# A change to a kernel

A Trainium2 kernel in raw Bass. Each change is traced through the code before it is run; then its result is given, and at the end why.

## The inputs

From the reference program:

~~~python
D_MODEL = 1024
BATCH = 1
SEQ = 1024
DEPTH = 2
DEC_BATCH = 8
DEC_SEQ = 4
PAST_LEN = 1024
PAGE_SIZE = 128
N_A = max(1, DEPTH // 2)
N_B = DEPTH - N_A
A_KDIM = 128
A_HEADS = D_MODEL // A_KDIM
A_VDIM = D_MODEL // A_HEADS
A_HK = A_HEADS * A_KDIM
A_HV = A_HEADS * A_VDIM
HGRN_CHUNK = 64
SB_HEAD_DIM = 64
SB_HEADS = D_MODEL // SB_HEAD_DIM
SB_HD = SB_HEADS * SB_HEAD_DIM
SB_BLOCK = 128
SB_BIAS_INIT = -6.0
D_FF = ((8 * D_MODEL // 3 + 255) // 256) * 256
PLE_DIM = 256
EPS = 1e-6
kernel_name = "yoco_hgrn2_stickbreaking_step"
_drawn_inputs = setup_inputs
def setup_inputs(seed: int = 0) -> dict:
    key = jax.random.key(seed)
    ks = jax.random.split(key, 32)
    n_pages = PAST_LEN // PAGE_SIZE
    n_used = DEC_BATCH * n_pages
    n_pool = n_used + n_used // 4
    f32 = jnp.float32
    def nrm(k, shape, scale=1.0):
        return jax.random.normal(k, shape, f32) * scale
    def gain(k, shape):
        return 1.0 + 0.02 * jax.random.normal(k, shape, f32)
    perm = jax.random.permutation(ks[0], n_pool).astype(jnp.int32)
    page_table = perm[:n_used].reshape(DEC_BATCH, n_pages)
    return {
        "x_prompt": nrm(ks[1], (BATCH, SEQ, D_MODEL)),
        "x_sample": nrm(ks[2], (DEC_BATCH, DEC_SEQ, D_MODEL)),
        "p_prompt": nrm(ks[3], (DEPTH, BATCH, SEQ, PLE_DIM)),
        "p_sample": nrm(ks[4], (DEPTH, DEC_BATCH, DEC_SEQ, PLE_DIM)),
        "state_hgrn": nrm(ks[5], (N_A, DEC_BATCH, A_HEADS, A_KDIM, A_VDIM), 0.3),
        "cache_k": nrm(ks[6], (n_pool, PAGE_SIZE, SB_HEADS, SB_HEAD_DIM)),
        "cache_v": nrm(ks[7], (n_pool, PAGE_SIZE, SB_HEADS, SB_HEAD_DIM)),
        "page_table": page_table,
        "a_lb": nrm(ks[8], (N_A + 1, A_HK), 0.1),
        "w_a_in": nrm(ks[9], (N_A, D_MODEL, 2 * A_HK + 2 * A_HV), D_MODEL ** -0.5),
        "g_a_onorm": gain(ks[10], (N_A, A_HV)),
        "w_a_o": nrm(ks[11], (N_A, A_HV, D_MODEL), A_HV ** -0.5),
        "g_kv": gain(ks[12], (D_MODEL,)),
        "w_kv": nrm(ks[13], (D_MODEL, 2 * SB_HD), D_MODEL ** -0.5),
        "w_b_q": nrm(ks[14], (N_B, D_MODEL, SB_HD), D_MODEL ** -0.5),
        "w_b_o": nrm(ks[15], (N_B, SB_HD, D_MODEL), SB_HD ** -0.5),
        "sb_bias": SB_BIAS_INIT + nrm(ks[24], (N_B, SB_HEADS), 0.1),
        "g_mix": gain(ks[16], (DEPTH, D_MODEL)),
        "g_ffn": gain(ks[17], (DEPTH, D_MODEL)),
        "w_ffn_in": nrm(ks[18], (DEPTH, D_MODEL, 2 * D_FF), D_MODEL ** -0.5),
        "w_ffn_out": nrm(ks[19], (DEPTH, D_FF, D_MODEL), D_FF ** -0.5),
        "g_ple": gain(ks[20], (DEPTH, D_MODEL)),
        "w_ple_in": nrm(ks[21], (DEPTH, PLE_DIM, D_MODEL), PLE_DIM ** -0.5),
        "w_ple_gate": nrm(ks[22], (DEPTH, D_MODEL, D_MODEL), D_MODEL ** -0.5),
        "g_final": gain(ks[23], (D_MODEL,)),
    }
def setup_inputs(seed=0):
    import zlib
    import numpy as np
    out = dict(_drawn_inputs(seed))
    spreads = {}
    factors = {'g_a_onorm': 5.338,
     'g_kv': 8.235,
     'sb_bias': 64.0,
     'g_mix': 2.714,
     'g_ffn': 3.393,
     'g_ple': 64.0,
     'g_final': 8.468,
     'w_b_q': 8.0,
     'w_b_o': 8.0}
    for name, (base, spread) in spreads.items():
        noise = np.random.default_rng([zlib.crc32(name.encode()), seed]).standard_normal(out[name].shape)
        drawn = base * np.exp(spread * noise) if base else spread * noise
        out[name] = __import__('jax').numpy.asarray(drawn.astype(out[name].dtype))
    for name, factor in factors.items():
        out[name] = (out[name] * factor).astype(out[name].dtype)
    return out
~~~

## The kernel

This version passes the check below. Parts that the changes do not touch are left out, as marked.

~~~python
from contextlib import ExitStack, contextmanager
from dataclasses import dataclass
import numpy as np
import concourse.bass as bass
from concourse import mybir
F32 = mybir.dt.float32
F32R = mybir.dt.float32r
BF16 = mybir.dt.bfloat16
I32 = mybir.dt.int32
ALU = mybir.AluOpType
ACT = mybir.ActivationFunctionType
AX_X = mybir.AxisListType.X
P = 128
D = 1024
KT = D // P
TP = 1024
NB, QS = 8, 4
TS = NB * QS
T = TP + TS
G = 3
GW = T // G
# ... lines 22 to 26 left out
HEADS_B = 16
PAIRS = HEADS_B // 2
HD = 64
# ... lines 30 to 41 left out
RING = 6
# ... lines 43 to 50 left out
N_O = 8
BEFORE = N_A + E_F + N_P + N_KV + N_Q
NSLAB = N_A + N_F + N_P + N_KV + N_Q + N_O + N_F + N_P
CHUNK = 512
PAGES = 4
LANES = 2
# ... lines 57 to 70 left out
    steps, units = [], {}
# ... lines 72 to 84 left out
        at = 16 * group + (0, 4, 8, 12)[phase]
# ... lines 86 to 88 left out
ATT, HALF_AFTER = attention_steps()
NATT = len(ATT)
ORDINAL = {i: n for n, i in enumerate(i for i, s in enumerate(ATT) if not s.sample)}
PROMPT = [i for i, s in enumerate(ATT) if not s.sample]
PER_PAIR = len(PROMPT) // PAIRS
SLOTS = NATT + 5
SAMPLED = {i: n for n, i in enumerate(i for i, s in enumerate(ATT) if s.sample)}
# ... lines 96 to 108 stand in the diff
    i = slot - 3
    if 0 <= i < NATT and not ATT[i].sample and ATT[i].last and ATT[i].query % 2:
# ... lines 111 to 140 left out
    def up(self, k=1):
        self.n += k
        return self.n + self.off
    def at(self):
        return self.n + self.off
@contextmanager
def looped(i, reps, **counts):
    for c, k in counts.values():
        c.off = i * k
    start = {n: c.n for n, (c, k) in counts.items()}
    yield
    for n, (c, k) in counts.items():
        assert c.n - start[n] == k, (n, c.n - start[n], k)
        c.n = start[n] + k * reps
        c.off = 0
# ... lines 156 to 160 left out
def wait(eng, sem, value):
    if isinstance(value, int) and value <= 0:
        return
    eng.wait_ge(sem, value)
def yoco_step(nc, wstream, xT, pT, state, kT_cache, v_cache, table, lbT, gains, g_on, sb_bias, bias_rows,
              yT, st_prompt, st_sample, kT_out, vT_out):
    with ExitStack() as ctx:
        def sb(name, shape, dt=F32):
            return ctx.enter_context(nc.sbuf_tensor(name, shape, dt))
        def sem(name):
            return ctx.enter_context(nc.semaphore(name))
        h_scratch = nc.dram_tensor("h_scratch", [P, KT, T], F32, kind="Internal").ap()
        qT_scratch = nc.dram_tensor("qT_scratch", [D, T], F32, kind="Internal").ap()
        psum = ctx.enter_context(nc.psum_tensor("psum", [P, 8, 512], F32))
        bank = [psum[:, i, :] for i in range(8)]
        h = sb("h", [P, KT, T])
        xh = sb("xh", [P, KT, T], F32R)
        xl_at = -(-nc.sbuf_base // 32) * 32
        xl = sb("xl", [P, KT, T], F32R)
# ... lines 180 to 220 left out
        sx_sum = sem("sx_sum")
# ... lines 222 to 231 left out
        unit_done = sem("unit_done")
        unit_free = sem("unit_free")
# ... lines 234 to 285 left out
        k_hi_done = sem("k_hi_done")
        kq_split = sem("kq_split")
# ... lines 288 to 294 stand in the diff
        z_done = sem("z_done")
        new_scores = sem("new_scores")
# ... lines 297 to 303 left out
        copied = sem("copied")
        av_done = sem("av_done")
        o_raw = sem("o_raw")
        o_hi = sem("o_hi")
        o_lo = sem("o_lo")
# ... lines 309 to 319 left out
        S = w.take(TILES_A, P)
# ... lines 321 to 330 left out
        w.at = 7184
# ... lines 332 to 340 left out
        w.at = -(-w.at // 8) * 8
# ... lines 342 to 344 left out
        w.at = WORK - PK * T - KT * GW
        both = w.take(KT * GW)
# ... lines 347 to 349 left out
        stage = both[:, 0:2 * T].rearrange("p (s t) -> p s t", s=2)
# ... lines 351 to 357 left out
        weights = w.take(LANES, CHUNK)
        remains = [w.take(LANES, CHUNK + 1) for _ in range(3)]
        dv = w.take(TP)
        w.at = 3 * LANES * CHUNK + 3 * LANES * (CHUNK + 1)
# ... lines 362 to 378 left out
        qs = sb("qs", [P, PAIRS, TS])
# ... lines 380 to 398 left out
        def cols(g):
            return slice(g * GW, (g + 1) * GW)
        def flat(ap):
            return ap.bitcast(F32)
        X1, GG, X2, X3, X4, GU = (bank[i][:, 0:GW] for i in (3, 4, 5, 0, 1, 2))
        DOWN = (bank[6][:, 0:GW], bank[7][:, 0:GW], X3, X4, GU)
        S1, S2, S3, S4 = range(4)
        def s_block(s, part, k):
            if s == S4:
                return (xh, xl)[part][:, k, cols(1)]
            return sx[:, s, part, k, :]
# ... lines 410 to 413 left out
        class Banks:
            def __init__(self):
                self.ring = G
            def next(self):
                self.ring += 1
                return bank[(self.ring - 1) % RING]
# ... lines 420 to 429 left out
        def split_order(late):
            first = [(g, k) for g in range(G - 1) for k in range(KT - late)]
# ... lines 432 to 437 left out
        def _(sp):
# ... lines 439 to 487 left out
            def load_rows(src, j):
                n = loads.up()
                sp.dma_start(raw[:, (n - 1) % 2, :], src[j * P:(j + 1) * P, 0:TP]).then_inc(kqv_in[(n - 1) % 2], 16)
            def load_unit(u):
                wait(sp, half_used, LANES * (u - 1))
                group, n = divmod(u, 16)
                src = kT_cache if n < 8 else v_cache
                sample, half = (n % 4, 1 - n // 4) if n < 8 else ((n - 8) // 2, n % 2)
# ... lines 496 to 505 left out
            for dst, src in ((kn, kT_out), (vnT, vT_out)):
                sp.dma_start(dst[:, :, :], src.rearrange("(j p) t -> p j t", p=P)[:, :, TP:T]).then_inc(kv_new, 16)
# ... lines 508 to 510 left out
            load_rows(qT_scratch, 0)
            sp.wait_ge(kq_split, 1)
            load_rows(vT_out, 0)
            sp.wait_ge(h_away, 16)
            sp.wait_ge(tb_in, 16)
            load_unit(0)
# ... lines 517 to 523 stand in the diff
                    sp.wait_ge(kq_split, 2 * j + 2)
                    load_rows(kT_out, j + 1)
                    sp.wait_ge(dv_done, j + 1)
                    load_rows(qT_scratch, j + 1)
# ... lines 528 to 532 left out
            sp.wait_ge(kq_split, 2 * PAIRS)
            load_slab(0)
            sp.wait_ge(dv_done, PAIRS)
# ... lines 536 to 552 left out
        def _(pool):
            own = Count()
            def did(ins):
                ins.then_inc(s_const, 1)
                pool.wait_ge(s_const, own.up())
# ... lines 558 to 582 left out
            def split(slot, place=None):
                i = ring.up()
                wait(pool, w_used, i - 1 if not isinstance(i, int) or i > 2 else 0)
                place = slot if place is None else place
                parts(slot, wh[:, place, :], wl[:, place, :])
            def split_pairs(pairs):
                with pool.Fori(0, pairs) as i, looped(i, pairs, n=(n, 2), ring=(ring, 2), made=(made, 2)):
                    split(0)
                    split(1)
# ... lines 592 to 627 left out
            def split_rounds():
                for i in turns(pool, ROUNDS, 1, n=(n, 4), ring=(ring, 20), made=(made, 20), downs=(downs, 2),
                               tees=(tees, 8)):
                    e = ring.at()
                    first = isinstance(i, int)
# ... lines 633 to 691 left out
            def split_rows(n, hi, lo):
# ... lines 693 to 697 left out
                nc.gpsimd.tensor_tensor(lo, raw[:, item % 2, :], flat(hi), ALU.subtract).then_inc(kq_split, 1)
            def split_pair(j):
                if j == 0:
                    pool.wait_ge(w_used, BEFORE - KT)
                elif j == 1:
                    pool.wait_ge(unit_done, U_Q)
                else:
                    pool.wait_ge(z_done, LANES * PER_PAIR * (j - 1))
                split_rows(2 * j, wh[:, j % 2, :], wl[:, j % 2, :])
                split_rows(2 * j + 1, ah[:, j % 2, 0:TP], al[:, j % 2, 0:TP])
            def value_steps(j):
                item = 3 * j + 2
                pool.wait_ge(kqv_in[item % 2], 16 * (item // 2 + 1))
                if j:
                    pool.wait_ge(turned, TURN["values", j - 1] + 1)
                v = raw[:, item % 2, :]
                nc.gpsimd.tensor_copy(dv[:, 0:1], v[:, 0:1])
                nc.gpsimd.tensor_tensor(dv[:, 1:TP], v[:, 1:TP], v[:, 0:TP - 1], ALU.subtract).then_inc(dv_done, 1)
            split_pair(0)
            value_steps(0)
            for j in range(PAIRS):
                if j + 1 < PAIRS:
                    split_pair(j + 1)
# ... lines 721 to 733 stand in the diff
            split_gates(U_F1)
        @block.scalar
        def _(act):
            own, sqs, nsums = Count(), Count(), Count()
            units = Count()
            def did(ins):
                ins.then_inc(aself, 1)
                act.wait_ge(aself, own.up())
# ... lines 742 to 748 left out
            def cast_x(gi, g, k):
                nc.scalar.activation(xh[:, k, cols(g)], h[:, k, cols(g)], ACT.Copy,
                                     scale=gain[:, gi, k:k + 1]).then_inc(xh_done, 1)
            def square(g, places=sq):
                i = sqs.up()
                wait(act, ssq_done, i - 2)
# ... lines 755 to 847 left out
            sums, copies, ones_in = Count(), Count(), Count()
            def s_input(gi, s, k):
                nc.scalar.activation(s_sum(s, k), h[:, k, cols(1)], ACT.Copy, scale=gain[:, gi, k:k + 1]).then_inc(sx_in, 1)
            def s_inputs(gi, k):
# ... lines 852 to 866 stand in the diff
            def silu(g):
                nc.scalar.activation(gate_s[:, cols(g)], gate_s[:, cols(g)], ACT.Silu).then_inc(gate_act, 1)
# ... lines 869 to 883 left out
            def ffn(gi, ready):
                norm(gi, ready)
                gate_groups(ACT.Silu)
                act.wait_ge(ssq_done, sqs.at())
# ... lines 888 to 901 stand in the diff
                    first_copied()
                    strassen(1, units.at())
# ... lines 904 to 912 left out
            def ple_start(gi, layer, first, ready):
                act.dma_start(praw, pT[bass.ds(layer, 1), :, :, :].rearrange("o p k t -> (o p) k t")).then_inc(p_in, 16)
                act.wait_ge(unit_free, first)
# ... lines 916 to 1015 left out
            def gates_of(i, e):
                s = ATT[i]
                if e == 0 and i >= 3:
                    act.wait_ge(turned, TURN["weights", i - 3] + 1)
# ... lines 1020 to 1022 left out
                if not s.sample:
                    act.wait_ge(z_done, LANES * ORDINAL[i] + e + 1)
                    head = 2 * s.pair + e
                    minus = nbias[:, head:head + 1]
                else:
                    if s.part == 2:
                        act.wait_ge(new_scores, LANES * s.group + e + 1)
                    else:
                        act.wait_ge(half_used, LANES * (16 * s.group + (3 if s.part == 1 else 7)) + e + 1)
# ... lines 1032 to 1034 left out
                if s.sample:
                    nc.scalar.activation(weights[:, e, 0:s.width], z, ACT.Sigmoid, bias=plus).then_inc(ps_done, 1)
            def copy_turned(event):
                kind, n = event
                act.wait_ge(turned, TURN[event] + 1)
                if kind == "new values":
                    out, src = vn.rearrange("p (a b) -> p a b", a=2), psum[0:TS, 3:5, :]
                elif kind == "values":
                    if n >= 2:
                        act.wait_ge(av_done, PER_PAIR * (n - 1))
                    out, src = v8[:, n % 2, :].rearrange("p (a b) -> p a b", a=2), psum[:, 3:5, :]
                elif kind == "weights" and not ATT[n].sample:
                    o = ORDINAL[n]
                    wait(act, av_done, o - 1)
                    out, src = wT[:, o % 2, :, 0:ATT[n].width], psum[:, 3:5, 0:ATT[n].width]
                    nc.scalar.activation(out, src, ACT.Copy, scale=-1.0, bias=1.0).then_inc(copied, 1)
                    return
                elif kind == "weights" and ATT[n].part == 2:
                    out, src = nT[0:TS, :, :], psum[0:TS, 3:5, 0:P]
                else:
                    half = ATT[n].part
                    out = sT[:, FULL * half:FULL * half + FULL, :, :].rearrange("p c e r -> p e c r")
                    src = psum[:, 3:5, :].rearrange("p e (c r) -> p e c r", c=FULL)
                nc.scalar.activation(out, src, ACT.Copy).then_inc(copied, 1)
            copy_turned(TURNS[0])
            act.wait_ge(stg_out[0], 16 * STORES)
            act.wait_ge(stg_out[1], 16 * STORES)
            for slot in range(SLOTS):
# ... lines 1063 to 1069 stand in the diff
                    for e in range(LANES):
                        for half in range(2):
                            at, src = sample_out(event[1], e, half)
                            last = nc.scalar.activation(by_sample(xh[at]), src, ACT.Copy)
                    last.then_inc(copied, 1)
                if slot < NATT:
                    gates_of(slot, 1)
                i = attended(slot)
                if i is not None:
                    n = PAIRS // 2 * ATT[i].pair + ATT[i].query // 2
                    act.wait_ge(av_done, ORDINAL[i] + 1)
                    wait(act, o_lo, n)
# ... lines 1082 to 1087 stand in the diff
                    for e in range(LANES):
                        nc.scalar.activation(o_rows[:, e, :], bank[6 + e], ACT.Copy).then_inc(os_copied, 1)
# ... lines 1090 to 1097 left out
        def _(dve):
            own, units = Count(), Count()
            xhs, sqs, rst = Count(), Count(), Count()
            def did(ins):
                ins.then_inc(dself, 1)
                dve.wait_ge(dself, own.up())
            scaled = [False]
            banks = Banks()
# ... lines 1106 to 1109 left out
            def evac(dst, ringed=True):
                for g in range(G):
                    dve.wait_ge(unit_done, units.up())
                    rms_known(g)
                    b = banks.next() if ringed else bank[(units.n - 1) % G]
                    nc.vector.tensor_tensor(dst[:, cols(g)], b[:, 0:GW], rstd[:, cols(g)], ALU.mult)\
                        .then_inc(unit_free, 1)
            def add_unit(n, g, ringed=True):
                dve.wait_ge(unit_done, units.up())
                b = banks.next() if ringed else bank[(units.n - 1) % G]
                nc.vector.tensor_tensor(h[:, n, cols(g)], h[:, n, cols(g)], b[:, 0:GW], ALU.add)\
                    .then_inc(unit_free, 1)
            def add_to_h(n, ringed=True):
                for g in range(G):
                    add_unit(n, g, ringed)
            def rest_of_x(gi, g, k):
                dve.wait_ge(xh_done, xhs.up())
                nc.vector.scalar_tensor_tensor(xl[:, k, cols(g)], h[:, k, cols(g)], gain[:, gi, k:k + 1],
                                               flat(xh[:, k, cols(g)]), ALU.mult, ALU.subtract)\
                    .then_inc(x_ready, 1)
            def sum_of_squares(g, places=sq, sums=ssq):
# ... lines 1131 to 1135 left out
                nc.vector.tensor_tensor(sums[:, g, :], s[:, 0, :], s[:, 1, :], ALU.add).then_inc(ssq_done, 1)
# ... lines 1137 to 1154 left out
            def projected(dst, g):
                dve.wait_ge(unit_done, units.up())
# ... lines 1157 to 1159 left out
            def keep_up(hd, point):
                for kind, i in fills(hd)[point]:
# ... lines 1162 to 1164 left out
                    if i == 0:
                        wait(dve, on_done, hd)
# ... lines 1167 to 1325 left out
            def up_and_split(buf):
                for g in range(G):
                    dve.wait_ge(unit_done, units.up())
# ... lines 1329 to 1339 left out
            e_in, sums, blocks, m1s, ones_in = Count(), Count(), Count(), Count(), Count()
            def s_rest(s, k):
                dve.wait_ge(sx_hi, blocks.up())
                nc.vector.tensor_tensor(s_block(s, 1, k), s_sum(s, k), flat(s_block(s, 0, k)), ALU.subtract).then_inc(sx_done, 1)
            def s_blocks(gi, ks):
                for k in ks:
                    low, high = gain[:, gi, k:k + 1], gain[:, gi, k + 4:k + 5]
                    s1, s2, s3 = (s_sum(s, k) for s in (S1, S2, S3))
                    dve.wait_ge(sx_in, e_in.up(2))
                    nc.vector.scalar_tensor_tensor(s1, h[:, k + 4, cols(1)], high, s1, ALU.mult, ALU.add).then_inc(sx_sum, 1)
                    dve.wait_ge(sx_sum, sums.up())
                    nc.vector.scalar_tensor_tensor(s2, h[:, k, cols(0)], low, s1, ALU.mult, ALU.subtract).then_inc(sx_sum, 1)
# ... lines 1352 to 1365 stand in the diff
                evacuated()
                dve.wait_ge(m1_copied, m1s.up())
                nc.vector.tensor_tensor(u2, u2, X2, ALU.add).then_inc(unit_free, 1)
# ... lines 1369 to 1377 left out
            def strassen(buf):
                dve.wait_ge(unit_free, units.at())
                evacuated()
                nc.vector.tensor_tensor(u3, u2, X3, ALU.add).then_inc(unit_free, 1)
                dve.wait_ge(unit_free, units.at())
                evacuated()
                nc.vector.tensor_tensor(up_s[:, cols(1)], u3, X4, ALU.add).then_inc(unit_free, 1)
# ... lines 1385 to 1390 left out
                nc.vector.tensor_tensor(gate_s[:, cols(1)], u2, X3, ALU.add).then_inc(unit_free, 1)
# ... lines 1392 to 1398 left out
                nc.vector.tensor_tensor(up_s[:, cols(0)], u2, X4, ALU.add).then_inc(unit_free, 1)
# ... lines 1400 to 1407 left out
            def add_down(first):
                for u in range(KT * G):
# ... lines 1410 to 1419 stand in the diff
                s_blocks(gi, (0, 1))
                evac(gate_s)
                s_blocks(gi, (2, 3))
                up_and_split(1)
                for i in turns(dve, ROUNDS, 1, un=(units, 40), ga=(gates, 6), hi=(his, 6), ms=(m1s, 2),
# ... lines 1425 to 1448 left out
            def p_rest():
                dve.wait_ge(a_hi, his.up())
                nc.vector.tensor_tensor(al[:, :, :], praw, flat(ah[:, :, :]), ALU.subtract).then_inc(a_ready, 1)
            def gate_evac(n, g):
                dve.wait_ge(unit_done, units.up())
                nc.vector.tensor_tensor(gate_rows[n % 2][:, cols(g)], banks.next()[:, 0:GW], rstd[:, cols(g)], ALU.mult)\
                    .then_inc(unit_free, 1)
            def gated(n, g):
                row = gate_rows[n % 2][:, cols(g)]
                dve.wait_ge(gate_act, gates.up())
                dve.wait_ge(unit_done, units.up())
                did(nc.vector.tensor_tensor(row, row, banks.next()[:, 0:GW], ALU.mult))
                nc.vector.tensor_tensor(h[:, n, cols(g)], h[:, n, cols(g)], row, ALU.add).then_inc(unit_free, 1)
            def first_gates():
                for g in range(G):
                    dve.wait_ge(unit_done, units.up())
# ... lines 1465 to 1525 left out
            def staged_tile(s, scale, next_gi=None):
                t = tiles.up()
                for g in range(G):
                    dve.wait_ge(unit_done, units.up())
                    rms_known(g)
                    if g == 0:
                        wait(dve, stg_out[s], ((tiles.n - 1) // 2) * 16 + tiles.off * 8)
                    nc.vector.scalar_tensor_tensor(stage[:, s, cols(g)], banks.next()[:, 0:GW], scale,
                                                   rstd[:, cols(g)], ALU.mult, ALU.mult).then_inc(unit_free, 1)
                    if next_gi is not None:
                        for k in range(KT):
                            rest_of_x(next_gi, g, k)
            def stage_tiles(scale, next_gi=None):
                for i in turns(dve, KT // 2 - 1, 1, un=(units, 2 * G), ti=(tiles, 2)):
                    for s in range(2):
                        staged_tile(s, scale)
                staged_tile(0, scale)
                staged_tile(1, scale, next_gi)
            ffn(G_PLE0, G_FFN0)
# ... lines 1545 to 1551 stand in the diff
            dve.wait_ge(kv_new, 48)
            nc.vector.tensor_scalar(nbias, biasB[:, :], -1.0, None, ALU.mult)
            nc.vector.tensor_scalar(nsbias, sbias, -1.0, None, ALU.mult)
            def query_blocks(group):
                for half in range(2):
                    r = slice(half * HD, (half + 1) * HD)
                    for b in range(4):
                        at = 8 * b + QS * half
# ... lines 1560 to 1566 stand in the diff
                    i, s = slot, ATT[slot]
                    r = remain(i)
                    lo = CHUNK - s.width
                    if not s.first:
                        dve.wait_ge(a_done, LANES * i)
                        if s.sample and s.part == 2:
# ... lines 1573 to 1581 left out
                    for e in range(LANES):
                        dve.wait_ge(s_ready, LANES * i + e + 1)
                        keep = r[:, e, lo:CHUNK][:, ::-1]
                        nc.vector.tensor_tensor_scan(keep, keep, keep, 1.0 if s.first else before[:, e, :],
                                                     ALU.mult, ALU.bypass).then_inc(scan_done if s.sample else a_done, 1)
# ... lines 1587 to 1598 left out
                for event in transposed_in(slot):
                    if event[0] == "outputs":
                        dve.wait_ge(copied, TURN[event] + 1)
                        for e in range(LANES):
                            for half in range(2):
                                at, src = sample_out(event[1], e, half)
                                last = nc.vector.tensor_tensor(by_sample(xl[at]), src, by_sample(flat(xh[at])), ALU.subtract)
                        last.then_inc(so_done, 1)
            for n in range(KT - 1):
                dve.wait_ge(h_back[n], 16)
                add_to_h(n)
            dve.wait_ge(h_back[KT - 1], 16)
            for g in range(G):
                add_unit(KT - 1, g)
                for k in range(KT):
                    rest_of_x(G_FFN1, g, k)
# ... lines 1615 to 1618 left out
        def _(pe):
            slabs, units, xs, norms = Count(), Count(), Count(), Count()
            mm = nc.tensor.matmul
            def slab():
                pe.wait_ge(w_ready, slabs.up() + packs[0])
                fresh[0] = True
                return (slabs.n - 1) % 2
            fresh, packs = [False], [0]
            banks = Banks()
            def unit_start(ringed):
                wait(pe, unit_free, units.up() - (RING if ringed else G))
            def exact(out, slot, tile, mh, ml, first, last, resumed=False):
                ws = slice(tile * P, (tile + 1) * P)
                ins = mm(out, wh[:, slot, ws], mh, start=first, stop=False, skip_group_check=resumed)
                if fresh[0]:
                    ins.then_inc(w_used, 1)
                    fresh[0] = False
                mm(out, wh[:, slot, ws], ml, start=False, stop=False, skip_group_check=resumed)
                return mm(out, wl[:, slot, ws], mh, start=False, stop=last, skip_group_check=resumed)
            def product_x(ringed=True, order=None, sums=False):
                slot = slab()
                for g in range(G):
                    unit_start(ringed)
                    b = banks.next() if ringed else bank[(units.n - 1) % G]
                    for k in range(KT):
                        if order is not None:
                            pe.wait_ge(x_ready, xs.at() + order.index((g, k)) + 1)
                        last = exact(b[:, 0:GW], slot, k, xh[:, k, cols(g)], xl[:, k, cols(g)], k == 0, k == KT - 1)
                    last.then_inc(unit_done, 1)
                    if sums:
                        square_sum(g)
                if order is not None:
                    xs.up(G * KT)
# ... lines 1652 to 1675 left out
            at_slab = [0]
# ... lines 1677 to 1754 left out
            def outputs(hd):
# ... lines 1756 to 1814 left out
            def first_units(slot):
# ... lines 1816 to 1822 left out
                for n, g, b in held:
                    exact(b[:, 0:GW], slot, 2 * n + 1, ah[:, 1, cols(g)], al[:, 1, cols(g)], False, True)\
                        .then_inc(unit_done, 1)
            def pair(last):
# ... lines 1827 to 1842 left out
            def part():
                pe.wait_ge(w_ready, slabs.up() + packs[0])
# ... lines 1845 to 1854 left out
            def blocks_done(n):
                pe.wait_ge(sx_done, 16 * layers.at() - 16 + n)
            def strassen_start(first=False):
                before = units.at()
                part()
                pe.wait_ge(unit_free, before - 4)
                four(X1, 0, x_block(0, 0), True, True).then_inc(m1_done, 1)
                pe.wait_ge(unit_free, before - 3)
# ... lines 1863 to 1869 stand in the diff
                before = units.at()
                part()
                pe.wait_ge(unit_free, gu)
# ... lines 1873 to 1878 stand in the diff
                four(X4, 0, block_of(S1), True, True).then_inc(unit_done, 1)
                part()
                pe.wait_ge(m1_copied, firsts.up())
                four(X1, 1, x_block(1, 0), False, True, True).then_inc(unit_done, 1)
                four(GG, 1, x_block(1, 2), False, True).then_inc(unit_done, 1)
                part()
                pe.wait_ge(unit_free, before + 1)
                four(X3, 2, x_block(1, 1), False, True, True).then_inc(unit_done, 1)
# ... lines 1887 to 1890 left out
                four(X4, 3, block_of(S4), False, True, True).then_inc(unit_done, 1)
                four(GU, 3, x_block(1, 2), False, True).then_inc(unit_done, 1)
                units.up(7)
            def down_pair():
# ... lines 1895 to 1903 left out
                for u in range(5):
                    g = u % G
                    exact(DOWN[u], 1, u // G * 2 + 1, ah[:, 1, cols(g)], al[:, 1, cols(g)], False, True)                        .then_inc(unit_done, 1)
                for u in range(5, KT * G):
# ... lines 1908 to 1913 left out
                    exact(DOWN[u % 5], place, tile + 1, ah[:, 1, cols(g)], al[:, 1, cols(g)], False, True)                        .then_inc(unit_done, 1)
                units.up(KT * G)
            def ffn():
# ... lines 1917 to 1921 left out
                for i in turns(pe, ROUNDS, 1, sl=(slabs, 20), un=(units, 40), ar=(ars, 6), fi=(firsts, 2)):
                    first = isinstance(i, int)
# ... lines 1924 to 1932 left out
            def p_products(n, ready):
                pe.wait_ge(w_ready, ready)
                for g in range(G):
# ... lines 1936 to 1943 left out
                    last.then_inc(unit_done, 1)
            def ple():
                parts = ars.up()
                first = slabs.at() + packs[0]
                for i, (kind, n) in enumerate(gate_slabs()):
                    if kind == "gate":
                        product_x(True, whole if n == 0 else None, n == 1)
                        continue
                    if n == 0:
# ... lines 1953 to 1958 stand in the diff
                rounds = n // 2 - 1
                with pe.Fori(0, rounds) as i, looped(i, rounds, sl=(slabs, 2), un=(units, 6)):
                    product_x()
                    product_x()
            ffn()
            ple()
            products(16, late, True)
            products(KT, whole)
            assert units.n == U_Q and slabs.n + packs[0] == BEFORE
            def turned_over(event):
                kind, n = event
                wait(pe, copied, TURN[event])
                if TURN[event] and TURNS[TURN[event] - 1][0] == "outputs":
                    pe.wait_ge(so_done, TURNS[TURN[event] - 1][1] + 1)
                if kind == "new values":
                    for j in range(PAIRS):
                        last = tr(bank[3 + j // 4][0:TS, j % 4 * P:(j % 4 + 1) * P], vnT[:, j, :], ident[:, :])
                elif kind == "values":
                    pe.wait_ge(dv_done, n + 1)
                    for c in range(KT):
                        last = tr(bank[3 + c // 4][:, c % 4 * P:(c % 4 + 1) * P], dv[:, c * P:(c + 1) * P], ident[:, :])
                elif kind == "weights":
                    for e in range(LANES):
                        pe.wait_ge(a_done, LANES * n + e + 1)
                        rows = min(P, ATT[n].width)
                        w = weights[:, e, :] if ATT[n].sample else remain(n)[:, e, CHUNK - ATT[n].width:CHUNK]
                        for c in range(-(-ATT[n].width // P)):
                            last = tr(bank[3 + e][0:rows, c * P:(c + 1) * P], w[:, c * P:c * P + rows], ident[:, :])
                else:
                    pe.wait_ge(os_copied, LANES * (n + 1))
                    for e in range(LANES):
                        for b in range(4):
                            last = tr(bank[3 + e][:, b * P:(b + 1) * P], o_rows[:, e, b * P:(b + 1) * P], ident[:, :])
                last.then_inc(turned, 1)
            def prompt_scores(i):
                s = ATT[i]
                o = ORDINAL[i]
                if o % PER_PAIR == 0:
                    pe.wait_ge(kq_split, 2 * s.pair + 2)
# ... lines 1998 to 2034 left out
            def page_values(u, e):
# ... lines 2036 to 2038 left out
                if n == 0:
                    pe.wait_ge(ps_done, LANES * SAMPLED[PART_STEP[group, 0]] + e + 1)
                    pe.wait_ge(copied, TURN["weights", PART_STEP[group, 0]] + 1)
# ... lines 2042 to 2053 left out
            def prompt_values(i):
                s, o = ATT[i], ORDINAL[i]
                pe.wait_ge(copied, TURN["weights", i] + 1)
                if s.first and s.query % 2 == 0:
                    wait(pe, o_raw, PAIRS // 2 * s.pair + s.query // 2)
# ... lines 2059 to 2071 left out
            for slot in range(SLOTS):
                if slot < NATT and not ATT[slot].sample:
                    prompt_scores(slot)
                elif slot < NATT and ATT[slot].part == 2:
                    new_key_scores(ATT[slot].group)
                elif slot < NATT:
# ... lines 2078 to 2084 stand in the diff
                    u, e = HALF_AFTER[slot]
                    if u % 16 < 8:
# ... lines 2087 to 2096 stand in the diff
                i = norms.up()
                pe.wait_ge(sq_added, KT - 3)
                if g == 2:
                    pe.wait_ge(rstd_done, i - 2)
                mm(bank[6 + g % 2][:, 0:GW], ones[:, :], ssq[:, g, :], start=True, stop=False)
# ... lines 2102 to 2106 left out
def kernel(x_prompt, x_sample, p_prompt, p_sample, state_hgrn, cache_k, cache_v, page_table, a_lb, w_a_in,
# ... lines 2108 to 2120 left out
    at = [0]
# ... lines 2122 to 2145 left out
    for part in (1, 0, 2, 3):
# ... lines 2147 to 2204 left out
    def split(a, *tail):
        return (_np.ascontiguousarray(a[:TP]).reshape(1, TP, *tail), _np.ascontiguousarray(a[TP:]).reshape(NB, QS, *tail))
    yp, ys = split(y, D)
    kp, ks = split(kk, HEADS_B, HD)
# ... lines 2209 to 2211 left out
~~~

## The check

Each version is built for the chip and then run in the instruction-level simulator with its race detector on. The run must end, and the outputs must be finite and agree with the reference within bounds. A version can fail by a data race, a semaphore race, a deadlock, NaN or inf, wrong values, a read of memory that it has not written, or a refusal by the build. The simulator fills memory that was never written with NaN and refuses most reads of bytes that still belong to an earlier tile.

## Change 1, to the kernel above

~~~diff
--- before.py
+++ after.py
@@ -96,13 +96,17 @@
 PART_STEP = {(s.group, s.part): i for i, s in enumerate(ATT) if s.sample}
 LAST_UNIT = {u // 16: i for i, (u, e) in HALF_AFTER.items() if u % 16 == 15 and e == LANES - 1}
 def transposed_in(slot):
-    events = [("values", 0)] if slot == 1 else []
-    if slot < NATT and not ATT[slot].sample and ORDINAL[slot] % PER_PAIR == 6 and ATT[slot].pair + 1 < PAIRS:
-        events.append(("values", ATT[slot].pair + 1))
+    events = []
     if 0 <= slot - 2 < NATT:
         events.append(("weights", slot - 2))
     events += [("outputs", g) for g in LAST_UNIT if LAST_UNIT[g] + 2 == slot]
-    return events
+    return events + values_turned_in(slot)
+def values_turned_in(slot):
+    if slot == 1:
+        return [("values", 0)]
+    if slot < NATT and not ATT[slot].sample and ORDINAL[slot] % PER_PAIR == 9 and ATT[slot].pair + 1 < PAIRS:
+        return [("values", ATT[slot].pair + 1)]
+    return []
 TURNS = [("new values", 0)] + [e for slot in range(SLOTS) for e in transposed_in(slot)]
 TURN = {e: n for n, e in enumerate(TURNS)}
 def attended(slot):
@@ -288,7 +292,6 @@
         consts = sem("consts")
         tb_in = sem("tb_in")
         kv_new = sem("kv_new")
-        q_new = sem("q_new")
         page_in = [sem("page_in0"), sem("page_in1")]
         half_used = sem("half_used")
         qblk_done = sem("qblk_done")
@@ -517,7 +520,6 @@
             load_unit(1)
             sp.wait_ge(stg_out[0], 16 * STORES)
             sp.wait_ge(stg_out[1], 16 * STORES)
-            sp.dma_start(qs[:, :, :], qT_scratch.rearrange("(j p) t -> p j t", p=P)[:, :, TP:T]).then_inc(q_new, 16)
             u = 2
             for j in range(PAIRS):
                 if j + 1 < PAIRS:
@@ -721,13 +723,16 @@
                     value_steps(j + 1)
                 for out in range(PAIRS // 2 * j, PAIRS // 2 * (j + 1)):
                     part = out % (PAIRS // 2)
+                    if j == PAIRS - 1 and part == 2:
+                        split(0)
                     at = (slice(None), j, slice(part * 2 * P, (part + 1) * 2 * P))
                     pool.wait_ge(o_raw, out + 1)
                     nc.gpsimd.tensor_copy(xh[at], o_pair).then_inc(o_hi, 1)
                     pool.wait_ge(o_hi, out + 1)
                     nc.gpsimd.tensor_tensor(xl[at], o_pair, flat(xh[at]), ALU.subtract).then_inc(o_lo, 1)
             pool.wait_ge(z_done, LANES * len(PROMPT))
-            split_pairs((N_O + 4) // 2)
+            split(1)
+            split_pairs((N_O + 4) // 2 - 1)
             split_rounds()
             split(0)
             split(1)
@@ -852,15 +857,18 @@
                 s_input(gi, S1, k)
                 s_input(gi, S3, k)
             def s_hi(s, k):
-                act.wait_ge(sx_sum, sums.up())
+                act.wait_ge(sx_sum, sums.at() + (12 + k if s == S4 else 3 * k + s) + 1)
                 nc.scalar.activation(s_block(s, 0, k), s_sum(s, k), ACT.Copy).then_inc(sx_hi, 1)
-            def s_blocks(gi, ks):
+            def s_blocks(ks):
                 for k in ks:
-                    for s in (S1, S2, S3):
-                        s_hi(s, k)
-            def s_last_block():
+                    s_hi(S2, k)
+            def s_last_blocks():
+                for k in range(4):
+                    s_hi(S1, k)
+                    s_hi(S3, k)
                 for k in range(4):
                     s_hi(S4, k)
+                sums.up(16)
             def first_copied():
                 act.wait_ge(m1_done, copies.up())
                 nc.scalar.activation(u2, X1, ACT.Copy).then_inc(m1_copied, 1)
@@ -888,14 +896,14 @@
                 for k in range(4):
                     s_inputs(gi, k)
                 hi_parts(0)
-                s_blocks(gi, (0, 1))
+                s_blocks((0, 1))
                 gate_groups(ACT.Silu)
-                s_blocks(gi, (2, 3))
+                s_blocks((2, 3))
                 hi_parts(1)
                 for i in turns(act, ROUNDS, 1, un=(units, 40), pr=(prods, 4), cp=(copies, 2), oi=(ones_in, 2)):
                     first_copied()
                     if isinstance(i, int):
-                        s_last_block()
+                        s_last_blocks()
                     units.up(KT * G)
                     strassen(0, units.at())
                     units.up(8)
@@ -1063,7 +1071,9 @@
                 if slot < NATT:
                     gates_of(slot, 0)
                 for event in transposed_in(slot):
-                    if event[0] != "outputs":
+                    if event[0] == "values":
+                        continue
+                    if event[0] == "weights":
                         copy_turned(event)
                         continue
                     act.wait_ge(turned, TURN[event] + 1)
@@ -1082,6 +1092,8 @@
                     half = ATT[i].query % 4 // 2
                     nc.scalar.activation(o_pair, bank[5][:, half * 2 * P:(half + 1) * 2 * P], ACT.Copy)\
                         .then_inc(o_raw, 1)
+                for event in values_turned_in(slot):
+                    copy_turned(event)
                 if slot - 1 in LAST_UNIT.values():
                     group = ATT[slot - 1].pair // 4
                     act.wait_ge(half_used, LANES * 16 * (group + 1))
@@ -1352,14 +1364,16 @@
                     nc.vector.scalar_tensor_tensor(s3, h[:, k, cols(0)], low, s3, ALU.mult, ALU.subtract).then_inc(sx_sum, 1)
                     sums.up(2)
                 for k in ks:
-                    for s in (S1, S2, S3):
-                        s_rest(s, k)
-            def s_last_sum(k):
+                    s_rest(S2, k)
+            def s_last_sum(k, step):
                 t = s_sum(S4, k)
-                did(nc.vector.tensor_tensor(t, flat(s_block(S2, 0, k)), flat(s_block(S2, 1, k)), ALU.add))
-                did(nc.vector.tensor_tensor(t, t, flat(xh[:, k + 4, cols(0)]), ALU.add))
-                nc.vector.tensor_tensor(t, t, flat(xl[:, k + 4, cols(0)]), ALU.add).then_inc(sx_sum, 1)
-                sums.up()
+                if step == 0:
+                    did(nc.vector.tensor_tensor(t, flat(s_block(S2, 0, k)), flat(s_block(S2, 1, k)), ALU.add))
+                elif step == 1:
+                    did(nc.vector.tensor_tensor(t, t, flat(xh[:, k + 4, cols(0)]), ALU.add))
+                else:
+                    nc.vector.tensor_tensor(t, t, flat(xl[:, k + 4, cols(0)]), ALU.add).then_inc(sx_sum, 1)
+                    sums.up()
             def evacuated():
                 dve.wait_ge(unit_done, units.up())
             def with_first():
@@ -1410,10 +1424,12 @@
                     n, g = u // G, u % G
                     evacuated()
                     nc.vector.tensor_tensor(h[:, n, cols(g)], h[:, n, cols(g)], DOWN[u % 5], ALU.add)                        .then_inc(unit_free, 1)
-                    if first and u % 5 == 2 and u < 20:
-                        s_last_sum(u // 5)
-                    elif first and u % 5 == 1 and u > 5:
-                        s_rest(S4, u // 5 - 1)
+                    if first and u < 8:
+                        s_rest(S3 if u % 2 else S1, u // 2)
+                    elif first and u % 4 < 3:
+                        s_last_sum(u // 4 - 2, u % 4)
+                    elif first:
+                        s_rest(S4, u // 4 - 2)
             def ffn(next_gi, gi):
                 evac(gate_s)
                 up_and_split(0)
@@ -1545,7 +1561,10 @@
             ple(G_KV)
             stage_tiles(1.0)
             stage_tiles(1.0, G_MIX1)
-            stage_tiles(HD ** -0.5)
+            for j in range(PAIRS):
+                staged_tile(j % 2, HD ** -0.5)
+                dve.wait_ge(unit_free, units.at())
+                did(nc.vector.tensor_copy(qs[:, j, :], stage[:, j % 2, TP:T]))
             assert units.n == U_Q
             carries = Count()
             dve.wait_ge(consts, 1)
@@ -1560,7 +1579,6 @@
                         t = 16 * group + QS * b
                         last = nc.vector.tensor_copy(qblk[r, :, b, at:at + QS], qs[r, :, t:t + QS])
                 last.then_inc(qblk_done, 1)
-            dve.wait_ge(q_new, 16)
             query_blocks(0)
             for slot in range(SLOTS):
                 if slot < NATT:
@@ -1863,7 +1881,7 @@
                 four(GG, 0, x_block(0, 2), True, False)
                 part()
                 if first:
-                    blocks_done(12)
+                    blocks_done(4)
                 four(X2, 1, block_of(S2), True, True).then_inc(unit_done, 1)
                 units.up()
             def strassen_rest(x3, x4, gu, first=False):
@@ -1873,6 +1891,8 @@
                 four(GU, 2, x_block(0, 2), True, False)
                 part()
                 pe.wait_ge(unit_free, x3)
+                if first:
+                    blocks_done(12)
                 four(X3, 3, block_of(S3), True, True).then_inc(unit_done, 1)
                 part()
                 pe.wait_ge(unit_free, x4)
@@ -1953,6 +1973,12 @@
                         pe.wait_ge(a_ready, parts)
                     p_products(n, first + i + 1)
                     packs[0] += 1
+            def ringed_unit(slot, g):
+                unit_start(True)
+                b = banks.next()
+                for k in range(KT):
+                    last = exact(b[:, 0:GW], slot, k, xh[:, k, cols(g)], xl[:, k, cols(g)], k == 0, k == KT - 1)
+                last.then_inc(unit_done, 1)
             def products(n, order=None, sums=False):
                 product_x(True, order)
                 product_x(sums=sums)
@@ -2078,7 +2104,8 @@
                     for e in range(LANES):
                         page_scores(16 * ATT[slot].group + (3 if ATT[slot].part == 1 else 7), e)
                 for event in transposed_in(slot):
-                    turned_over(event)
+                    if event[0] != "values":
+                        turned_over(event)
                 if 0 <= slot - 3 < NATT and not ATT[slot - 3].sample:
                     prompt_values(slot - 3)
                 if slot in HALF_AFTER:
@@ -2087,10 +2114,23 @@
                         page_scores(u, e)
                     else:
                         page_values(u, e)
+                for event in values_turned_in(slot):
+                    turned_over(event)
+                if slot == NATT + 1:
+                    at_slab[0] = slab()
+                    pe.wait_ge(o_lo, PAIRS * PAIRS // 2 - 2)
+                    ringed_unit(at_slab[0], 0)
+                elif slot == NATT + 3:
+                    pe.wait_ge(o_lo, PAIRS * PAIRS // 2 - 1)
+                    ringed_unit(at_slab[0], 1)
             pe.wait_ge(copied, len(TURNS))
             pe.wait_ge(o_lo, PAIRS * PAIRS // 2)
             pe.wait_ge(so_done, 2)
-            products(N_O)
+            ringed_unit(at_slab[0], 2)
+            product_x()
+            with pe.Fori(0, N_O // 2 - 1) as i, looped(i, N_O // 2 - 1, sl=(slabs, 2), un=(units, 6)):
+                product_x()
+                product_x()
             ffn()
             ple()
             for g in range(G):
~~~

### Trace

1. Hunks in diff order.
 - `transposed_in` / `values_turned_in`: values events go last in a slot, at ordinal residue 9 instead of 6. Touches banks 3, 4, `turned`, `copied`, `v8`, `dv`.
 - `q_new` and the SP load of `qs` are removed.
 - Pool: slab `split(0)` before output 30, then `split(1)`, then five pairs. Touches `wh`, `wl`, `w_used`, `w_ready`.
 - ACT: `s_hi` takes computed `sx_sum` values; only S2 is cast early, and S1, S3, S4 come in `s_last_blocks`.
 - ACT: values are copied after the `o_pair` copy.
 - DVE: `s_rest` for S1/S3 and three-step S4 sums inside `add_down`; `qs` is copied from `stage`; the `q_new` wait is gone.
 - PE: `blocks_done(4)` before S2 and `blocks_done(12)` before S3; `ringed_unit`; values turned last; output units 0 and 1 issued at slots NATT+1 and NATT+3, unit 2 after the loop, then one product and a loop of three pairs.

2. Turn order. TURNS lists weights, outputs, values in each slot. PE issues weights/outputs, `prompt_values`, pages, values; ACT copies in the same event order. Slot 1 gives `("values", 0)` as event 1, and slot 2 gives weights 0. For pair n the values are turned at ordinal 12(n-1)+9 (twelve chunks a pair), and first needed in `prompt_values` of ordinal 12n. That waits for `TURN["weights", i] + 1`, a later event. Overwriting `v8[:, n % 2]` waits for `av_done` 12(n-1), which is all of pair n-2. If outputs precede values, `turned_over` waits for `so_done`, because the preceding event is outputs.

3. Does the later turn starve Pool or SP? `value_steps(j+1)` waits for values j to be turned, at ordinal 9 of pair j-1. For j≥1 Pool has by then already handled every output of pair j-1, which needs ordinal 11 of that pair. No new dependence arises, so there is no cycle here.

4. `qs`. For each j, `staged_tile` issues three units, then `dve.wait_ge(unit_free, units.at())` covers all three writes of `stage[:, j % 2]`, and `did(...)` completes the copy before query blocks are built. Columns 1024 to 1055 lie in g=2. The store DMA only reads `stage`. The values carry the same scale as those stored, and both operands are SBUF fp32. `kv_new` 48 is still awaited.

5. Strassen sums. DVE raises `sx_sum` as s1, s2, s3 per k: value 3k+s+1, the formula in `s_hi`; S4 is 13+k. `sums.up(16)` closes the layer. `sx_hi` order on ACT: S2 four times, then S1 0, S3 0, S1 1, ..., then S4. DVE takes S2 four times; u=0..7 alternate S1, S3; u=11, 15, 19, 23 take S4. The orders agree, and the total is 4+8+4=16.

6. PE needs S2 at count 4, and S3 then S1 at 12. S4 is read last; the lines around 1887 are left out. S2's low parts are read back by `s_last_sum` on DVE: PE waited for `sx_done` 4 before X2, and DVE waited for X2's `unit_done`, so this closes. ACT reaches `s_last_blocks` after `m1_done`, which PE raises with X1 before the down units, so u=0 does not block for ever. The placement of `s_sum` is left out; the verdict does not use it.

7. Pool slab. `split(0)` writes `wh[:, 0]` after output 29, when pair 6's scores (its `wh[:, 0]` rows) are finished. `split(1)` follows `z_done` for all prompt steps. Total 1+1+10=12, unchanged. `split(1)` waits for `w_used` from slab 0's first matmul, which PE issues at NATT+1; PE needs only `o_lo` 30 there. No deadlock.

8. Data for the early units. `cols(0)` is 0..351: parts 0 and 1, outputs 28 and 29, `o_lo` 30. `cols(1)` is 352..703: parts 1 and 2, `o_lo` 31. `cols(2)` waits for 32 and `so_done` 2. All operands are covered.

9. Which bank does `ringed_unit(…, 0)` write? `Banks` starts with `self.ring = G`, so `next()` first returns `bank[3]`. Printed ringed groups: `ffn` begins with gate, up, gate, up = 12 units; `ple` has 24 gate and 24 p units; `products(16)` 48; `products(KT)` 24. Each is a multiple of six, and a loop body advances the Python ring by six. Some callers are left out, so a cross-check is due.

10. Cross-check: `X1, GG, X2, X3, X4, GU` are banks 3, 4, 5, 0, 1, 2. `strassen_start` writes bank 3 after `unit_free` ≥ before-4 and bank 4 after before-3. Following twelve ringed units this is safe if the last six were 3, 4, 5, 0, 1, 2 (needs before-5 and before-4). Had the ring stood at 0, bank 3 would need before-2, and the passing code would race. The ring therefore stands at 3 there, and the later groups keep it. Output units 0, 1, 2 take banks 3, 4, 5.

11. Slot NATT+1 on PE. `transposed_in` contains `("weights", NATT-1)`; `turned_over` transposes into `bank[3 + e]`, banks 3 and 4, and increments `turned`. ACT then does `copy_turned`, reading `psum[:, 3:5, ...]`, and raises `copied`. Next on PE, `prompt_values(NATT-2)` waits for `TURN["weights", NATT-2] + 1`, an older event. No values event falls here, since `slot < NATT` fails. Then come `slab()`, `o_lo` ≥ 30, `unit_start` and the matmul with start=True into bank 3.

12. Does one of these waits imply ACT's copy of weights NATT-1? `w_ready` comes from Pool's `split(0)`, issued after output 29. `o_lo` 30 implies `o_raw` 30, an ACT copy several steps before this slot. `unit_free` asks for projection units finished before attention. None reaches the copy. The old code had `pe.wait_ge(copied, len(TURNS))` ahead of every output product; now it stands only ahead of unit 2.

13. ACT's copy starts only after `turned`, and PE goes straight on, so write and read overlap in bank 3. The Trainium skill, in "PSUM — Partial Sum Buffer", states that a TensorE write and a ScalarE read on one bank and quadrant at once are a collision, and tells authors to guard by bank. The transposed weights may also be overwritten before they are copied.

14. Slot NATT+3, bank 4. For a last prompt step, `prompt_values(NATT-1)` at NATT+2 waited for the weights copy, so that unit is ordered after it. Unit 2 in bank 5 follows `o_lo` 32, hence the last `o_raw` copy.

15. Weighing: turn order, `qs`, Strassen counts and slab counts close. The remaining fault is bank 3 at slot NATT+1, written by PE with nothing ordering ACT's read of the last transposed weights. It rests on the ring position, argued from printed counts and the `strassen_start` waits; a ring at 0 would leave the change clean. The forecast is a data race on PSUM bank 3.

Verdict before the run: it fails with a data race (chance of passing: 30 in 100).

### Result

The version failed with a data race.

~~~text
PsumBankConflict: PSUM bank conflict (core 0): Activation READ(psum) and the earlier PE WRITE(psum) both use PSUM bank 3, partitions 0-31, and nothing orders them: the earlier instruction is PE instruction #14793 and engine Activation is only synchronized with PE instructions through #14780.
Prior Instruction I-22171 :  PE Matmult out=[dt.float32@psum_set+1536:[[4096, 128], [1, 352]]] in=[dt.float32r@xl_set+1056:[[8448, 128], [1, 352]], dt.float32r@wh_set+128:[[2048, 128], [1, 128]]] start_tensor_calc=False stop_tensor_calc=False tile_size=(128, 128) tile_position=(0, 0) 
Current Instruction I-5608 : ACT Activation wait:S[av_done]>=94 out=[dt.float32@work_set+7174:[[12900, 128], [1, 1024]]] in=[dt.float32@psum_set+1536:[[4096, 128], [1, 1024]], 1, -1, 0] func=ActivationFunctionType.Copy  update:S[copied]++1
~~~

## Trying a fix

Steps 11 to 13 found it: PE #14793, a 352-column matmul into bank 3, is output unit 0; Activation's `av_done` 94 marks the weights copy of ordinal 95. PE must await `copied` and, for DVE's reads of turned outputs, `so_done` before unit 0.

~~~diff
--- before.py
+++ after.py
@@ -2118,4 +2118,6 @@
                     turned_over(event)
                 if slot == NATT + 1:
+                    pe.wait_ge(copied, len(TURNS))
+                    pe.wait_ge(so_done, 2)
                     at_slab[0] = slab()
                     pe.wait_ge(o_lo, PAIRS * PAIRS // 2 - 2)
@@ -2124,7 +2126,5 @@
                     pe.wait_ge(o_lo, PAIRS * PAIRS // 2 - 1)
                     ringed_unit(at_slab[0], 1)
-            pe.wait_ge(copied, len(TURNS))
             pe.wait_ge(o_lo, PAIRS * PAIRS // 2)
-            pe.wait_ge(so_done, 2)
             ringed_unit(at_slab[0], 2)
             product_x()
~~~

The last weights turn falls in slot NATT+1, and outputs come no later, so `len(TURNS)` is reachable there. The copy needs `av_done` 94, which `prompt_values` has supplied by then. Banks 3 and 4 are free before units 0 and 1, which stay early. The risk is a later fault in the final projection or the second feed-forward part, hidden so far; left-out memory placements keep it open. Chance of passing: 77 in 100.

The patched version passed the check.

The run confirms that the patched version passes the check; it was not run on a chip. The `copied` wait cures the fault, and unit 0 still precedes `prompt_values(NATT - 1)`. "PE must await" `so_done` overstates the need for a new wait. Outputs turned after the last weights would have made PE wait for the weights copy in `turned_over`, so the failing run shows that outputs are not the last turn, and `turned_over` had already waited for `so_done`. No run tested the `so_done` move alone.

## Why change 1 failed

The deciding rule is in the message and in the Trainium skill's "PSUM — Partial Sum Buffer": two engines on one bank and quadrant must be ordered. Before the change, `pe.wait_ge(copied, len(TURNS))` preceded every output product. A run on a chip could go wrong: where the two accesses overlap, the page gives a collision error and wrong reads, and the matmul could also overwrite uncopied weights.

The trace in hindsight. The forecast was right. Steps 11 to 13 decided it, and steps 9 and 10 supplied the bank by counting ringed units and testing the ring against `before-4` and `before-3`; some callers are left out, and the failing run settles that doubt for unit 0. The failing run also shows that the message's ordinal 95 is step NATT-1: had any turn followed its weights, `turned_over` would have made PE wait for their copy before unit 0. The end of step 12 is loose: the `copied` wait stood ahead of unit 2 and of every later product, and only units 0 and 1 escaped it. Step 14's ordering for bank 4 assumes a last prompt step; the patched version no longer needs that, since its waits stand ahead of both early units. It passed with the ring left in place.

To carry over. When matmuls are moved ahead of a wait that used to guard them all, work out which PSUM bank the rotating allocator hands each one. Then check that every other engine's earlier read or write of that bank and quadrant is covered by a wait the moved matmul still has.
